# A change to a kernel

A Trainium2 kernel in raw Bass. Each change is traced through the code before it is run; then its result is given, and at the end why.

## The inputs

From the reference program:

~~~python
D_MODEL = 1024
BATCH = 1
SEQ = 256
DEPTH = 2
CHUNK = 64
QBLOCK = 128
HEAD_DIM = 64
N_GROUPS = 4
GROUP_HEADS = D_MODEL // (N_GROUPS * HEAD_DIM)
GROUP_WIDTH = GROUP_HEADS * HEAD_DIM
D_MIX = N_GROUPS * GROUP_WIDTH
IDX_HEADS = 8
IDX_DIM = 32
TOPK_MAX = 256
T5_BUCKETS = 32
T5_MAX_DIST = 128
Q_LORA = 192
KV_LORA = 128
MLA_NOPE = HEAD_DIM
MLA_ROPE = HEAD_DIM // 2
MLA_V = HEAD_DIM
ROPE_THETA = 10000.0
LEFT_CHUNKS = 8
MAX_REL = 256
N_EXPERTS = 64
TOP_K = 8
D_EXPERT = D_MODEL // 4
D_SHARED = D_EXPERT
ROUTED_SCALE = 2.5
ALPHA = (2 * DEPTH) ** 0.25
BETA = (8 * DEPTH) ** -0.25
LN_EPS = 1e-5
RMS_EPS = 1e-6
IN_SIZES = (3 * GROUP_WIDTH, GROUP_HEADS, 3 * GROUP_WIDTH, IDX_HEADS * IDX_DIM, IDX_DIM, IDX_HEADS,
            Q_LORA, KV_LORA, MLA_ROPE, 3 * GROUP_WIDTH)
IN_SPLITS = tuple(int(v) for v in np.cumsum(IN_SIZES)[:-1])
D_IN = sum(IN_SIZES)
kernel_name = 'hybrid_fox_dsa_mla_chunkband_moe_deepnorm'
_drawn_inputs = setup_inputs
def setup_inputs(seed: int = 0) -> dict:
    key = jax.random.key(seed)
    ks = jax.random.split(key, 20)
    def nrm(k, shape, scale):
        return jax.random.normal(k, shape, jnp.float32) * scale
    return {
        'x': nrm(ks[0], (BATCH, SEQ, D_MODEL), 1.0),
        'w_in': nrm(ks[1], (DEPTH, D_MODEL, D_IN), D_MODEL ** -0.5),
        'b_forget': jax.random.uniform(ks[2], (DEPTH, GROUP_HEADS), jnp.float32, 1.0, 4.0),
        'mla_q_norm': 1.0 + nrm(ks[3], (DEPTH, Q_LORA), 0.02),
        'mla_kv_norm': 1.0 + nrm(ks[4], (DEPTH, KV_LORA), 0.02),
        'w_mla_uq': nrm(ks[5], (DEPTH, Q_LORA, GROUP_HEADS * (MLA_NOPE + MLA_ROPE)), Q_LORA ** -0.5),
        'w_mla_ukv': nrm(ks[6], (DEPTH, KV_LORA, GROUP_HEADS * (MLA_NOPE + MLA_V)), KV_LORA ** -0.5),
        't5_rel_bias': nrm(ks[7], (T5_BUCKETS, GROUP_HEADS), 0.5),
        'chunk_rel_bias': nrm(ks[8], (DEPTH, GROUP_HEADS, 2 * MAX_REL + 1), 0.5),
        'w_out': nrm(ks[9], (DEPTH, D_MIX, D_MODEL), BETA * D_MIX ** -0.5),
        'ln1_g': 1.0 + nrm(ks[10], (DEPTH, D_MODEL), 0.02),
        'ln1_b': nrm(ks[11], (DEPTH, D_MODEL), 0.02),
        'w_router': nrm(ks[12], (DEPTH, D_MODEL, N_EXPERTS), D_MODEL ** -0.5),
        'router_bias': nrm(ks[13], (DEPTH, N_EXPERTS), 0.01),
        'w_exp_gu': nrm(ks[14], (DEPTH, N_EXPERTS, D_MODEL, 2 * D_EXPERT), D_MODEL ** -0.5),
        'w_exp_down': nrm(ks[15], (DEPTH, N_EXPERTS, D_EXPERT, D_MODEL), BETA * D_EXPERT ** -0.5),
        'w_sh_gu': nrm(ks[16], (DEPTH, D_MODEL, 2 * D_SHARED), D_MODEL ** -0.5),
        'w_sh_down': nrm(ks[17], (DEPTH, D_SHARED, D_MODEL), BETA * D_SHARED ** -0.5),
        'ln2_g': 1.0 + nrm(ks[18], (DEPTH, D_MODEL), 0.02),
        'ln2_b': nrm(ks[19], (DEPTH, D_MODEL), 0.02),
    }
def setup_inputs(seed=0):
    import zlib
    import numpy as np
    out = dict(_drawn_inputs(seed))
    spreads = {}
    factors = {'mla_q_norm': 8.0, 'mla_kv_norm': 8.0}
    for name, (base, spread) in spreads.items():
        noise = np.random.default_rng([zlib.crc32(name.encode()), seed]).standard_normal(out[name].shape)
        drawn = base * np.exp(spread * noise) if base else spread * noise
        out[name] = __import__('jax').numpy.asarray(drawn.astype(out[name].dtype))
    for name, factor in factors.items():
        out[name] = (out[name] * factor).astype(out[name].dtype)
    return out
~~~

## The kernel

This version passes the check below. Parts that the changes do not touch are left out, as marked.

~~~python
from contextlib import ExitStack
import concourse.bass as bass
from concourse import mybir
F32 = mybir.dt.float32
F32R = mybir.dt.float32r
ALU = mybir.AluOpType
ACT = mybir.ActivationFunctionType
AX_X = mybir.AxisListType.X
P = 128
BIG = -1e30
TAKEN = -3e38
LN_EPS = 1e-5
RMS_EPS = 1e-6
ROUTED_SCALE = 2.5
HANKEL = 384
def build(nc, x, w_in, b_forget, mla_q_norm, mla_kv_norm, w_mla_uq, w_mla_ukv, t5_rel_bias,
          chunk_rel_bias, w_out, ln1_g, ln1_b, w_router, router_bias, w_exp_gu, w_exp_down,
          w_sh_gu, w_sh_down, ln2_g, ln2_b, rope_tab, t5_onehot, ones_row, out):
    _, SEQ, D = x.shape
    DEPTH = w_in.shape[0]
    NE, FF = w_exp_gu.shape[1], w_exp_down.shape[2]
    NT = SEQ // P
    KC = D // P
    FC = FF // P
    NH = b_forget.shape[1]
    HD = D // 4 // NH
    GW = NH * HD
    CHUNK = 64
    IH, IDM = 8, 32
    NSEL = SEQ // 4
    QL, KVL = mla_q_norm.shape[1], mla_kv_norm.shape[1]
    NOPE, ROPE = 64, 32
    RH = ROPE // 2
    MQ = NOPE + ROPE
    ALPHA = float((2 * DEPTH) ** 0.25)
    assert (NT, KC, FC, NH, HD, GW) == (2, 8, 2, 4, 64, 256)
    FOX, DSA = 0, 3 * GW + NH
    IQ = DSA + 3 * GW
    IK = IQ + IH * IDM
    CQ = IK + IDM + IH
    CKV = CQ + QL
    BAND = CKV + KVL + ROPE
    UNITS = [(IQ, 256), (IK, 256), (CKV, 256), (FOX + 512, 256 + NH), (DSA, 256), (DSA + 256, 256),
             (DSA + 512, 256), (FOX, 256), (FOX + 256, 256), (BAND, 256), (BAND + 256, 256), (BAND + 512, 256)]
    LAST_JOB = [0, 2, 3, 5, 6, 7, 8, 9, 10, 11, 12, 13]
    NIN = len(UNITS)
    NOUT = D // 256
    NPRE = NIN + NOUT
    RING = 6
    SLOT_F = KC * (256 + NH)
    NX = NE + 1
    PAIRS = NE // 2
    def slot(k):
        return (k + RING - (NPRE + 3) % RING) % RING
    def fills(k):
        return sum(slot(j) == slot(k) for j in range(k))
    PER_SLOT = [fills(NPRE + 3 + s) + PAIRS for s in range(RING)]
    assert slot(NPRE + 3) == 0
    NJOBS, STEPS = 14, 8
    ctx = ExitStack()
    with ctx:
        at = [nc.sbuf_base + (-nc.sbuf_base) % 64]
        def sb(name, shape, dt=F32, where=None):
            cur = at if where is None else where
            size = 4
            for n in shape[1:]:
                size *= n
            t = nc.alloc_sbuf_tensor_at(name, shape, dt, offset=cur[0])
            cur[0] += size + (-size) % 32
            return t
        def sem(name):
            return ctx.enter_context(nc.semaphore(name))
        x_tok = sb("x_tok", [P, NT, D])
        x_hi = sb("x_hi", [P, KC, SEQ], F32R)
        x_lo = sb("x_lo", [P, KC, SEQ], F32R)
# ... lines 76 to 91 left out
        w_hi_odd = sb("w_hi_odd", [P, KC * (256 + NH)], F32R, where=rope_base)
# ... lines 93 to 106 left out
        t5_w = sb("t5_w", [32, NH])
        raw_r = sb("raw_r", [P, RING, SLOT_F], F32R, where=list(at))
        raw = sb("raw", [P, RING, SLOT_F])
        shared_base = at[0]
        gu_hi = sb("gu_hi", [P, 2, KC, 2 * FF], F32R)
        gu_lo = sb("gu_lo", [P, 2, KC, 2 * FF], F32R)
        dn_hi = sb("dn_hi", [P, 2, FC, D], F32R)
        dn_lo = sb("dn_lo", [P, 2, FC, D], F32R)
        shared_end = at[0]
        assert shared_end <= nc.sbuf_usable_end, (shared_end, nc.sbuf_usable_end)
        w = [shared_base]
        w2 = [shared_base + KC * 2 * FF * 4]
        w_hi_even = sb("w_hi_even", [P, KC * 256], F32R, where=list(w2))
        x_t = sb("x_t", [P, KC, SEQ], where=w2)
        mixed_t = sb("mixed_t", [P, KC, SEQ], where=w2)
        iq_t = sb("iq_t", [P, 2, SEQ], where=w)
        ik_t = sb("ik_t", [P, SEQ], where=w)
        qk_t = {g: (sb(f"{g}_q_t", [P, 2, SEQ], where=w), sb(f"{g}_k_t", [P, 2, SEQ], where=w))
                for g in ("fox", "dsa", "band")}
        assert w[0] <= shared_base + KC * 2 * FF * 4
        w = w2
        v_tok = {g: sb(f"{g}_v", [P, NT, GW], where=w) for g in ("fox", "dsa", "mla", "band")}
        mq_t = sb("mq_t", [MQ, NH, SEQ], where=w)
        mk_t = sb("mk_t", [MQ, NH, SEQ], where=w)
# ... lines 131 to 171 left out
        ps = ctx.enter_context(nc.psum_tensor("ps", [P, 8, 512], F32))
        t5_dram = nc.dram_tensor("t5_by_distance", (NH, HANKEL), F32, kind="Internal").ap()
        gates_dram = nc.dram_tensor("gates_by_expert", (NE, SEQ), F32, kind="Internal").ap()
        x_loaded = sem("x_loaded")
        consts_loaded = sem("consts_loaded")
        pool_step = sem("pool_step")
        consts_built = sem("consts_built")
        t5_ps = sem("t5_ps")
        t5_sb = sem("t5_sb")
        t5_stored = sem("t5_stored")
        t5_loaded = sem("t5_loaded")
        raw_loaded = [sem(f"raw_loaded{s}") for s in range(RING)]
        params_loaded = sem("params_loaded")
        ln2_loaded = sem("ln2_loaded")
        PARAMS = 13
        PER = {}
        START = {}
        def layer_sem(name, n, start=0):
            s = sem(name)
            PER[s], START[s] = n, start
            return s
        split_done = layer_sem("split_done", 3 * NX, 1)
        hi_done = layer_sem("hi_done", 3 * NX)
        var_ready = layer_sem("var_ready", 1 + 2 * NT)
        root_ready = layer_sem("root_ready", 1 + 2 * NT)
        bias_ready = layer_sem("bias_ready", 1)
        xt_ps = layer_sem("xt_ps", 4)
        xt_hi_sb = layer_sem("xt_hi_sb", 4)
        xt_sb = layer_sem("xt_sb", 4)
        w_hi_ready = layer_sem("w_hi_ready", 2 * NIN)
        w_lo_ready = layer_sem("w_lo_ready", 2 * NIN)
        job_ps = layer_sem("job_ps", NJOBS)
        job_sb = layer_sem("job_sb", NJOBS)
        idx_ps = layer_sem("idx_ps", NT)
        relu_sb = layer_sem("relu_sb", NT)
        latent_ready = layer_sem("latent_ready", 1)
        latent_ps = layer_sem("latent_ps", 1)
        latent_sb = layer_sem("latent_sb", 1)
        f_exp_ready = layer_sem("f_exp_ready", 1)
        f_one_ready = layer_sem("f_one_ready", 1)
# ... lines 212 to 223 left out
        mla_t_sb = layer_sem("mla_t_sb", 1)
        qk_ps = layer_sem("qk_ps", STEPS)
        max_ready = layer_sem("max_ready", STEPS)
        exp_done = layer_sem("exp_done", STEPS)
        probs_ready = layer_sem("probs_ready", STEPS)
        probs_t_ps = layer_sem("probs_t_ps", STEPS)
        probs_t_sb = layer_sem("probs_t_sb", STEPS)
        pv_ps = layer_sem("pv_ps", STEPS)
        pv_sb = layer_sem("pv_sb", STEPS)
        outproj_ps = layer_sem("outproj_ps", NOUT + 1)
        x_mid = layer_sem("x_mid", NT)
        xt2_ps = layer_sem("xt2_ps", 4)
        x_hi_sb = layer_sem("x_hi_sb", 4)
        xt2_sb = layer_sem("xt2_sb", 4)
        x_t_sb = layer_sem("x_t_sb", 1)
        router_ps = layer_sem("router_ps", 1)
        scores_ready = layer_sem("scores_ready", 1)
        gates_ready = layer_sem("gates_ready", 1)
        gates_t_ps = layer_sem("gates_t_ps", 1)
# ... lines 243 to 250 left out
        x_next = layer_sem("x_next", NT, NT)
        x_stored = sem("x_stored")
        def done(layer, s, k):
            return layer * PER[s] + k + START[s]
        def unit_loaded(layer, k, extra=0):
            s = slot(k)
            return raw_loaded[s], layer * (16 * PER_SLOT[s]) + extra + 16 * (fills(k) + 1)
        def slot_count(layer, n, s):
            before = PER_SLOT[s] - PAIRS
            if isinstance(n, int) and n == 0:
                return layer * (16 * PER_SLOT[s]) + 16 * before
            return layer * (16 * PER_SLOT[s]) + (n - s // 3 - 1) * 8 + 16 * (before + 1)
        def read(sp, layer, k):
            if k < NIN:
                sp.wait_ge(job_ps, done(layer, job_ps, LAST_JOB[k] + 1))
            else:
                sp.wait_ge(outproj_ps, done(layer, outproj_ps, k - NIN + 2))
        def w_in_unit(layer, k):
            c0, n = UNITS[k]
            return w_in[layer, :, c0:c0 + n].rearrange("(p c) n -> p c n", c=KC)
        def in_slot(k, n, ring=raw):
            return ring[:, slot(k), 0:KC * n].rearrange("p (c n) -> p c n", c=KC)
        def high_part(k):
            n = UNITS[k][1]
            return (w_hi_odd if k % 2 else w_hi_even)[:, 0:KC * n].rearrange("p (c n) -> p c n", c=KC)
        def expert_units(e, s0):
            return [raw[:, s0 + u, 0:4 * 2 * FF].rearrange("p (c n) -> p c n", c=4) for u in range(2)] \
                + [raw[:, s0 + 2, 0:FC * D].rearrange("p (c n) -> p c n", c=FC)]
        def expert_sources(gu, down):
            gu3 = gu.rearrange("(p c) n -> p c n", c=KC)
            return [gu3[:, 0:4, :], gu3[:, 4:8, :], down.rearrange("(c p) n -> p c n", p=P)]
        GROUPS = [("dsa", 1), ("band", 3), ("fox", 0), ("mla", 2)]
        PLAN = [(g, place, t) for g, place in GROUPS for t in (1, 0)]
        def qk_out(i, t):
            wd = P * (t + 1)
            return ps[:, 2 * (i % 2):2 * (i % 2) + 2, 0:2 * wd].rearrange("p r (h s) -> p r h s", h=2)
        prog = ctx.enter_context(nc.Block())
        @prog.sync
        def _(sp):
            for t in range(NT):
                sp.dma_start(x_tok[:, t, :], x[0, t * P:(t + 1) * P, :]).then_inc(x_loaded, 16)
            sp.dma_start(rope_cs[:], rope_tab.rearrange("(t p) a r -> p t a r", p=P)).then_inc(consts_loaded, 16)
            with sp.Fori(0, DEPTH) as layer:
                sp.lower_ap_dma(w_in_unit(layer, 7))
                for k in range(NPRE + 3):
                    if k == RING:
                        sp.wait_ge(x_next, done(layer, x_next, 0))
                        sp.wait_ge(t5_stored, 16)
                        sp.dma_start(t5_hankel[:], bass.AP(t5_dram.tensor, 0, [[1, P], [HANKEL, NH], [1, SEQ]]))\
                            .then_inc(params_loaded, 16)
                    if k < RING:
                        sp.wait_ge(split_done, done(layer, split_done, 0))
                    else:
                        read(sp, layer, k - RING)
                    if k < NIN:
                        n = UNITS[k][1]
                        sp.dma_start(in_slot(k, n), w_in_unit(layer, k)).then_inc(raw_loaded[slot(k)], 16)
                    elif k < NPRE:
                        c0 = 256 * (k - NIN)
                        sp.dma_start(in_slot(k, 256),
                                     w_out[layer, :, c0:c0 + 256].rearrange("(c p) n -> p c n", p=P))\
                            .then_inc(raw_loaded[slot(k)], 16)
                    else:
                        u = k - NPRE
                        sp.dma_start(expert_units(0, slot(NPRE))[u], expert_sources(w_sh_gu[layer], w_sh_down[layer])[u])\
                            .then_inc(raw_loaded[slot(k)], 16)
                for s in range(RING):
                    k = NPRE + 3 + s - RING
                    if k < NPRE:
                        read(sp, layer, k)
                    else:
                        sp.wait_ge(split_done, done(layer, split_done, k - NPRE + 1))
                    e = s // 3
                    sp.dma_start(expert_units(0, 3 * e)[s % 3],
                                 expert_sources(w_exp_gu[layer, e], w_exp_down[layer, e])[s % 3])\
                        .then_inc(raw_loaded[s], 16)
                sp.wait_ge(x_mid, done(layer, x_mid, NT))
                sp.dma_start(ln_g[:], ln2_g[layer].partition_broadcast(P)).then_inc(ln2_loaded, 16)
                sp.dma_start(ln_b[:], ln2_b[layer].partition_broadcast(P)).then_inc(ln2_loaded, 16)
                with sp.Fori(1, PAIRS) as pair:
                    for s in range(RING):
                        sp.wait_ge(split_done, done(layer, split_done, pair * RING + (3 - RING + s + 1)))
                        e = s // 3
                        sp.dma_start(expert_units(0, 3 * e)[s % 3],
                                     expert_sources(w_exp_gu[layer, pair * 2 + e], w_exp_down[layer, pair * 2 + e])[s % 3])\
                            .then_inc(raw_loaded[s], 16)
            sp.wait_ge(x_next, done(DEPTH, x_next, 0))
            for t in range(NT):
                sp.dma_start(out[0, t * P:(t + 1) * P, :], x_tok[:, t, :]).then_inc(x_stored, 16)
            sp.wait_ge(x_stored, 16 * NT)
        @prog.gpsimd
        def _(pool):
            pool.memset(ident[:], 0.0).then_inc(pool_step, 1)
            pool.memset(causal[:], 0.0).then_inc(pool_step, 1)
            pool.memset(block[:], 0.0).then_inc(pool_step, 1)
            pool.memset(head_rows[:], 0.0).then_inc(pool_step, 1)
            pool.wait_ge(pool_step, 4)
            pool.affine_select(out=ident[:], in_=ident[:], compare_op=ALU.not_equal, fill=1.0, base=0,
                               pattern=[[-1, P]], channel_multiplier=1).then_inc(consts_built, 1)
            pool.affine_select(out=causal[:], in_=causal[:], compare_op=ALU.is_ge, fill=BIG, base=P,
                               pattern=[[-1, SEQ]], channel_multiplier=1).then_inc(consts_built, 1)
            pool.memset(block[0:CHUNK, SEQ - CHUNK:SEQ], BIG).then_inc(consts_built, 1)
            pool.affine_select(out=head_rows[:], in_=head_rows[:], compare_op=ALU.not_equal, fill=1.0, base=0,
                               pattern=[[-1, NH], [0, P]], channel_multiplier=1).then_inc(consts_built, 1)
            with pool.Fori(0, DEPTH) as layer:
                for k in range(NIN):
                    for half in range(2):
                        chunks = slice(4 * half, 4 * half + 4)
                        pool.wait_ge(w_hi_ready, done(layer, w_hi_ready, 2 * k + half + 1))
                        pool.tensor_tensor(in_slot(k, UNITS[k][1], raw_r)[:, chunks, :], in_slot(k, UNITS[k][1])[:, chunks, :],
                                           high_part(k)[:, chunks, :], ALU.subtract).then_inc(w_lo_ready, 1)
        @prog.tensor
        def _(pe):
            pe.wait_ge(t5_loaded, 32)
            nc.tensor.matmul(ps[0:NH, 7, 0:HANKEL], t5_w[:], t5_hot[:], start=True, stop=True).then_inc(t5_ps, 1)
            pe.wait_ge(consts_built, 4)
            pe.wait_ge(x_loaded, 16 * NT)
            pe.wait_ge(t5_sb, 1)
            def transpose_x(layer, bank, tile_ready, before, signal):
                for t in range(NT):
                    pe.wait_ge(tile_ready, done(layer, tile_ready, before + t))
                    for b in range(4):
                        for c in (2 * b, 2 * b + 1):
                            o = SEQ * (c % 2) + P * t
                            last = nc.tensor.transpose(ps[:, bank + b, o:o + P], x_tok[:, t, c:D:KC], ident[:])
                        if t == NT - 1:
                            last.then_inc(signal, 1)
            def three(o, layer, k, token, feature, n, transposed, first):
                wh, wl = high_part(k), in_slot(k, UNITS[k][1], raw_r)
                for c in range(KC):
                    if first and c % 4 == 0:
                        pe.wait_ge(w_lo_ready, done(layer, w_lo_ready, 2 * k + c // 4 + 1))
                    if k == 0 and c % 2 == 0:
                        pe.wait_ge(xt_sb, done(layer, xt_sb, c // 2 + 1))
                    xh, xl = x_hi[:, c, token], x_lo[:, c, token]
                    h, l = wh[:, c, feature:feature + n], wl[:, c, feature:feature + n]
                    for i, (a, b) in enumerate(((h, xh), (h, xl), (l, xh)) if transposed else ((xh, h), (xl, h), (xh, l))):
                        last = nc.tensor.matmul(o, a, b, start=(c == 0 and i == 0), stop=(c == KC - 1 and i == 2))
                return last
            def columns(o, layer, k, c0, n, first):
                return three(o, layer, k, slice(0, SEQ), c0, n, True, first)
            def rows(o, layer, k):
                for t in range(NT):
                    last = three(o[:, t * 256:(t + 1) * 256], layer, k, slice(t * P, (t + 1) * P), 0, 256, False, t == 0)
                return last
            for s in (gu_done, down_done):
                pe.sem_inc(s, 1)
            with pe.Fori(0, DEPTH) as layer:
                def job(j):
                    if j >= 4:
                        pe.wait_ge(job_sb, done(layer, job_sb, j - 3))
                    return ps[:, 4 + j % 4, :]
                def project_t(j, k):
                    o = job(j)
                    columns(o[:, 0:SEQ], layer, k, 0, P, True)
                    columns(o[:, SEQ:2 * SEQ], layer, k, P, P, False).then_inc(job_ps, 1)
                def project_rows(j, k):
                    rows(job(j), layer, k).then_inc(job_ps, 1)
                def index_dots(t):
                    wd = P * (t + 1)
                    for h in range(IH):
                        r, i = h % 4, h // 4
                        last = nc.tensor.matmul(ps[:, r, i * wd:(i + 1) * wd],
                                                iq_t[IDM * r:IDM * (r + 1), i, t * P:(t + 1) * P],
                                                ik_t[IDM * r:IDM * (r + 1), 0:wd], start=True, stop=True)
                    last.then_inc(idx_ps, 1)
                transpose_x(layer, 0, x_next, 1 - NT, xt_ps)
                project_t(0, 0)
                columns(job(1)[0:IDM, 0:SEQ], layer, 1, 0, IDM, True).then_inc(job_ps, 1)
                project_rows(2, 1)
                project_rows(3, 2)
                project_rows(4, 3)
                columns(job(5)[0:NH, 0:SEQ], layer, 3, GW, NH, False).then_inc(job_ps, 1)
                index_dots(1)
                project_t(6, 4)
# ... lines 426 to 475 left out
                pe.wait_ge(mla_t_sb, done(layer, mla_t_sb, 1))
                pe.wait_ge(job_sb, done(layer, job_sb, NJOBS))
                def query_key(i):
                    g, _, t = PLAN[i]
# ... lines 480 to 490 left out
                def transpose_probs(i):
                    t = PLAN[i][2]
                    pe.wait_ge(probs_ready, done(layer, probs_ready, i + 1))
                    if i >= 1:
                        pe.wait_ge(probs_t_sb, done(layer, probs_t_sb, i))
                    for s in range(t + 1):
                        for h in range(NH):
                            last = nc.tensor.transpose(ps[:, 4 + s, h * P:(h + 1) * P],
                                                       probs[:, i % 2, h, s * P:(s + 1) * P], ident[:])
                    last.then_inc(probs_t_ps, 1)
                def values(i):
                    g, _, t = PLAN[i]
                    pe.wait_ge(probs_t_sb, done(layer, probs_t_sb, i + 1))
                    if i >= 2:
                        pe.wait_ge(pv_sb, done(layer, pv_sb, i - 1))
                    for h in range(NH):
                        r0 = HD * (h % 2)
                        for s in range(t + 1):
                            last = nc.tensor.matmul(ps[r0:r0 + HD, 6 + i % 2, (h // 2) * P:(h // 2 + 1) * P],
                                                    v_tok[g][:, s, h * HD:(h + 1) * HD],
                                                    probs_t[:, i % 2, s, 2 * (h % 2) + h // 2, :],
                                                    start=(s == 0), stop=(s == t))
                    last.then_inc(pv_ps, 1)
                query_key(0)
                query_key(1)
                for i in range(STEPS):
                    if i + 2 < STEPS:
                        query_key(i + 2)
                    transpose_probs(i)
                    if i >= 1:
                        values(i - 1)
                values(STEPS - 1)
                pe.wait_ge(pv_sb, done(layer, pv_sb, STEPS))
                for t in range(NT):
                    for u in range(NOUT):
                        if t == 0:
                            s, n = unit_loaded(layer, NIN + u)
                            pe.wait_ge(s, n)
                        wt = in_slot(NIN + u, 256)
                        for c in range(KC):
                            last = nc.tensor.matmul(ps[:, 2 * t + u // 2, 256 * (u % 2):256 * (u % 2 + 1)],
                                                    mixed_t[:, c, t * P:(t + 1) * P], wt[:, c, :],
                                                    start=(c == 0), stop=(c == KC - 1))
                        if t == 1 or u == NOUT - 1:
                            last.then_inc(outproj_ps, 1)
                transpose_x(layer, 4, x_mid, 1, xt2_ps)
                def gate_up(n, b, part=range(2 * FC), first=False):
                    for f in part:
                        o = ps[:, 2 * b + f // 2, SEQ * (f % 2):SEQ * (f % 2 + 1)]
                        for c in range(KC):
                            if f == 0 and c % 4 == 0:
                                pe.wait_ge(split_done, done(layer, split_done, n * 3 + (1 + c // 4)))
                            if f == 0 and first and c % 2 == 0:
                                pe.wait_ge(xt2_sb, done(layer, xt2_sb, c // 2 + 1))
                            hi, lo = gu_hi[:, b, c, f * P:(f + 1) * P], gu_lo[:, b, c, f * P:(f + 1) * P]
                            nc.tensor.matmul(o, hi, x_hi[:, c, :], start=(c == 0), stop=False)
                            nc.tensor.matmul(o, hi, x_lo[:, c, :], start=False, stop=False)
                            last = nc.tensor.matmul(o, lo, x_hi[:, c, :], start=False, stop=(c == KC - 1))
                    if f == 2 * FC - 1:
                        last.then_inc(gu_done, 1)
                def down(n, b, final=False):
                    pe.wait_ge(a_ready, done(layer, a_ready, n + 1))
                    pe.wait_ge(split_done, done(layer, split_done, n * 3 + 3))
                    for t in range(NT):
                        for half in range(2):
                            o = ps[:, 4 + 2 * t + half, :]
                            for c in range(FC):
                                ah, al = a_hi[:, b, c, t * P:(t + 1) * P], a_lo[:, b, c, t * P:(t + 1) * P]
# ... lines 559 to 573 left out
                pe.wait_ge(gates_ready, done(layer, gates_ready, 1))
                nc.tensor.transpose(ps[0:NT * NE, 3, 0:P], scores[:].rearrange("p t n -> p (t n)"), ident[:])\
                    .then_inc(gates_t_ps, 1)
                for b in range(2 * NT):
                    if b == 2 * NT - 1:
                        pe.wait_ge(gates_t_sb, done(layer, gates_t_sb, 1))
                    last = nc.tensor.matmul(ps[:, 4 + b, :], zeros[:], x_hi[:, 0:2, :], start=True, stop=False,
                                            skip_group_check=True)
                last.then_inc(down_done, 1)
# ... lines 583 to 588 left out
        @prog.scalar
        def _(act):
            act.dma_start(t5_hot[:], t5_onehot).then_inc(t5_loaded, 16)
            act.dma_start(t5_w[:], t5_rel_bias).then_inc(t5_loaded, 16)
            act.wait_ge(t5_ps, 1)
            nc.scalar.copy(t5_row[:], ps[0:NH, 7, 0:HANKEL]).then_inc(t5_sb, 1)
            act.wait_ge(t5_sb, 1)
            act.dma_start(t5_dram, t5_row[:]).then_inc(t5_stored, 16)
            with act.Fori(0, DEPTH) as layer:
                def split_in(k):
                    s, n = unit_loaded(layer, k)
                    act.wait_ge(s, n)
                    for half in range(2):
                        chunks = slice(4 * half, 4 * half + 4)
                        nc.scalar.copy(high_part(k)[:, chunks, :], in_slot(k, UNITS[k][1])[:, chunks, :]).then_inc(w_hi_ready, 1)
                act.wait_ge(gu_done, done(layer, gu_done, 0))
                split_in(0)
                for b in range(4):
                    act.wait_ge(xt_ps, done(layer, xt_ps, b + 1))
                    nc.scalar.copy(x_hi[:, 2 * b:2 * b + 2, :].rearrange("p c t -> p (c t)"), ps[:, b, :]).then_inc(xt_hi_sb, 1)
                split_in(1)
                act.wait_ge(x_next, done(layer, x_next, 0))
                REL = chunk_rel_bias.shape[2]
                first = REL // 2 - (P - 1)
                for dst, src in (
                        (w_uq[:, 0, :], w_mla_uq[layer, 0:P, :]),
                        (w_uq[0:QL - P, 1, :], w_mla_uq[layer, P:QL, :]),
                        (w_ukv[:], w_mla_ukv[layer].rearrange("k (h n) -> k h n", h=NH)),
                        (hankel[:], bass.AP(chunk_rel_bias.tensor, layer * (NH * REL) + first, [[1, P], [REL, NH], [1, SEQ]])),
                        (b_f[:], b_forget[layer].rearrange("(h a) -> h a", a=1)),
                        (q_gain[:, 0, :], mla_q_norm[layer, 0:P].rearrange("(k a) -> k a", a=1)),
                        (q_gain[0:QL - P, 1, :], mla_q_norm[layer, P:QL].rearrange("(k a) -> k a", a=1)),
                        (kv_gain[:], mla_kv_norm[layer].rearrange("(k a) -> k a", a=1)),
                        (w_rt[:], w_router[layer].rearrange("(p c) n -> p c n", c=KC)),
                        (rt_bias[:], router_bias[layer].partition_broadcast(P)),
                        (ln_g[:], ln1_g[layer].partition_broadcast(P)),
                        (ln_b[:], ln1_b[layer].partition_broadcast(P))):
                    act.dma_start(dst, src).then_inc(params_loaded, 16)
                act.dma_start(gate_bc[:, 0, :], ones_row.partition_broadcast(P)).then_inc(gate_loaded[0], 16)
                def bank(j):
                    act.wait_ge(job_ps, done(layer, job_ps, j + 1))
                    if j in LAST_JOB and LAST_JOB.index(j) + 2 < NIN:
                        split_in(LAST_JOB.index(j) + 2)
                    return ps[:, 4 + j % 4, :]
                nc.scalar.copy(iq_t[:].rearrange("p a t -> p (a t)"), bank(0)).then_inc(job_sb, 1)
                o = bank(1)
                for r in range(4):
                    last = nc.scalar.copy(ik_t[IDM * r:IDM * (r + 1), :], o[0:IDM, 0:SEQ])
                last.then_inc(job_sb, 1)
                o = bank(2).rearrange("p (t n) -> p t n", t=NT)[:, :, IDM:IDM + IH + QL]
                nc.scalar.mul(iw[:], o[:, :, 0:IH], float(IH ** -0.5 * IDM ** -0.5))
                nc.scalar.copy(cq_tok[:], o[:, :, IH:])
                for t in range(NT):
                    if t:
# ... lines 643 to 645 left out
                o = bank(3).rearrange("p (t n) -> p t n", t=NT)[:, :, 0:KVL + ROPE]
                nc.scalar.copy(ckv_tok[:], o)
                for t in range(NT):
                    act.drain()
# ... lines 650 to 652 left out
                nc.scalar.activation(rms[:], rms[:], ACT.Sqrt).then_inc(root_ready, 1)
                nc.scalar.copy(v_tok["fox"][:].rearrange("p t n -> p (t n)"), bank(4)).then_inc(job_sb, 1)
                act.wait_ge(params_loaded, (layer + 1) * 16 * PARAMS)
                o = bank(5)[0:NH, 0:SEQ]
                nc.scalar.activation(f_abs[:], o, ACT.Abs, bias=b_f[:])
                nc.scalar.activation(f_z[:], o, ACT.Identity, bias=b_f[:]).then_inc(job_sb, 1)
                def relus(t, dst):
                    act.wait_ge(idx_ps, done(layer, idx_ps, 2 - t))
                    wd = P * (t + 1)
                    for r in range(4):
                        last = nc.scalar.activation(dst[:, r:IH:4, :], ps[:, r, 0:2 * wd].rearrange("p (i s) -> p i s", i=2),
                                                    ACT.Relu)
                    last.then_inc(relu_sb, 1)
                act.wait_ge(bias_ready, done(layer, bias_ready, 1))
                relus(1, relu1)
                nc.scalar.mul(qk_t["dsa"][0][:].rearrange("p a t -> p (a t)"), bank(6), HD ** -0.5).then_inc(job_sb, 1)
                nc.scalar.copy(qk_t["dsa"][1][:].rearrange("p a t -> p (a t)"), bank(7)).then_inc(job_sb, 1)
                act.drain()
                nc.scalar.activation(f_abs[:], f_abs[:], ACT.Exp, scale=-1.0).then_inc(f_exp_ready, 1)
                relus(0, relu0)
                nc.scalar.copy(v_tok["dsa"][:].rearrange("p t n -> p (t n)"), bank(8)).then_inc(job_sb, 1)
                act.wait_ge(f_one_ready, done(layer, f_one_ready, 1))
                nc.scalar.activation(f_abs[:], f_abs[:], ACT.Ln).then_inc(f_log_ready, 1)
# ... lines 676 to 678 left out
                nc.scalar.mul(ckv_t[:], ps[:, 0, SEQ:2 * SEQ], kv_gain[:]).then_inc(latent_sb, 1)
                nc.scalar.mul(qk_t["fox"][0][:].rearrange("p a t -> p (a t)"), bank(9), HD ** -0.5).then_inc(job_sb, 1)
                nc.scalar.copy(qk_t["fox"][1][:].rearrange("p a t -> p (a t)"), bank(10)).then_inc(job_sb, 1)
                act.wait_ge(mla_q_ps, done(layer, mla_q_ps, 1))
                for t in range(NT):
# ... lines 684 to 688 left out
                last.then_inc(mla_kn_sb, 1)
                nc.scalar.mul(qk_t["band"][0][:].rearrange("p a t -> p (a t)"), bank(11), HD ** -0.5).then_inc(job_sb, 1)
                act.wait_ge(mla_v_ps, done(layer, mla_v_ps, 1))
                nc.scalar.copy(v_tok["mla"][:].rearrange("p t n -> p (t n)"), ps[:, 0, :]).then_inc(mla_v_sb, 1)
                nc.scalar.copy(qk_t["band"][1][:].rearrange("p a t -> p (a t)"), bank(12)).then_inc(job_sb, 1)
                act.wait_ge(mla_t_ps, done(layer, mla_t_ps, 1))
                for t in range(NT):
# ... lines 696 to 698 left out
                last.then_inc(mla_t_sb, 1)
                nc.scalar.copy(v_tok["band"][:].rearrange("p t n -> p (t n)"), bank(13)).then_inc(job_sb, 1)
                for i in range(STEPS + 2):
                    if i < STEPS:
                        t = PLAN[i][2]
                        act.wait_ge(max_ready, done(layer, max_ready, i + 1))
                        if i >= 2:
# ... lines 706 to 710 left out
                        last.then_inc(exp_done, 1)
                    if 1 <= i <= STEPS:
                        j = i - 1
                        act.wait_ge(probs_t_ps, done(layer, probs_t_ps, j + 1))
                        if j >= 2:
                            act.wait_ge(pv_ps, done(layer, pv_ps, j - 1))
                        for s in range(PLAN[j][2] + 1):
                            last = nc.scalar.copy(probs_t[:, j % 2, s].rearrange("p h q -> p (h q)"), ps[:, 4 + s, :])
                        last.then_inc(probs_t_sb, 1)
                    if i >= 2:
                        j = i - 2
                        _, place, t = PLAN[j]
                        act.wait_ge(pv_ps, done(layer, pv_ps, j + 1))
                        nc.scalar.copy(mixed_t[:, 2 * place:2 * place + 2, t * P:(t + 1) * P],
                                       ps[:, 6 + j % 2, 0:2 * P].rearrange("p (a q) -> p a q", a=2)).then_inc(pv_sb, 1)
                def split_hi(n, u, b, s):
                    act.wait_ge(raw_loaded[s], slot_count(layer, n, s))
                    src = raw[:, s, 0:2048]
                    if u < 2:
                        dst = gu_hi[:, b, 4 * u:4 * u + 4, :].rearrange("p c n -> p (c n)")
                    else:
                        dst = dn_hi[:, b].rearrange("p c n -> p (c n)")
                    nc.scalar.copy(dst, src).then_inc(hi_done, 1)
                for u in range(2):
                    split_hi(0, u, 0, slot(NPRE + u))
                for t in range(NT):
                    act.wait_ge(var_ready, done(layer, var_ready, 2 + t))
                    nc.scalar.activation(rstd[:, t, :], rstd[:, t, :], ACT.Sqrt).then_inc(root_ready, 1)
                for b in range(4):
                    act.wait_ge(xt2_ps, done(layer, xt2_ps, b + 1))
                    nc.scalar.copy(x_hi[:, 2 * b:2 * b + 2, :].rearrange("p c t -> p (c t)"), ps[:, 4 + b, :]).then_inc(x_hi_sb, 1)
                for b in range(4):
                    act.wait_ge(xt2_sb, done(layer, xt2_sb, b + 1))
                    last = nc.scalar.copy(x_t[:, 2 * b:2 * b + 2, :].rearrange("p c t -> p (c t)"), ps[:, 4 + b, :])
                last.then_inc(x_t_sb, 1)
                act.wait_ge(router_ps, done(layer, router_ps, 1))
# ... lines 747 to 757 left out
                def silus(n, b):
                    act.wait_ge(gu_done, done(layer, gu_done, n + 1))
                    act.wait_ge(a_ready, done(layer, a_ready, n))
                    nc.scalar.activation(silu[:].rearrange("p c t -> p (c t)"), ps[:, 2 * b, :], ACT.Silu).then_inc(silu_done, 1)
                def expert_step(n, b, e, ahead=True):
                    silus(n, b)
                    act.wait_ge(gates_stored, done(layer, gates_stored, 16))
                    act.dma_start(gate_bc[:, 1 - b, :], gates_dram[e].partition_broadcast(P))\
                        .then_inc(gate_loaded[1 - b], 16)
                    act.wait_ge(down_done, done(layer, down_done, n + 1))
                    split_hi(n + 1, 2, 1 - b, 3 * b + 2)
                    if ahead:
                        for u in range(2):
                            split_hi(n + 2, u, b, 3 * (1 - b) + u)
# ... lines 772 to 781 left out
        def _(dve):
# ... lines 783 to 802 left out
            with dve.Fori(0, DEPTH) as layer:
# ... lines 804 to 828 left out
                def index_scores(t, relu):
                    dve.wait_ge(relu_sb, done(layer, relu_sb, 2 - t))
                    wd = P * (t + 1)
                    nc.vector.tensor_scalar(drop[t][:], relu[:, 0, :], iw[:, t, 0:1], None, ALU.mult)
                    for h in range(1, IH):
                        dve.drain()
                        nc.vector.scalar_tensor_tensor(drop[t][:], relu[:, h, :], iw[:, t, h:h + 1], drop[t][:],
                                                       ALU.mult, ALU.add)
                    dve.drain()
                    nc.vector.memset(drop[t][0:CHUNK, wd - CHUNK:wd], BIG)
                def mark_top(t, rounds):
                    for _ in range(rounds):
                        dve.drain()
                        nc.vector.max(idx_top[:], drop[t][:])
                        dve.drain()
                        nc.vector.match_replace(drop[t][:], idx_top[:], drop[t][:], TAKEN)
                def keep_top(t, rounds):
                    mark_top(t, rounds)
                    dve.drain()
                    nc.vector.tensor_scalar(drop[t][:], drop[t][:], TAKEN, BIG, ALU.not_equal, ALU.mult)
# ... lines 849 to 852 left out
                dve.wait_ge(f_log_ready, done(layer, f_log_ready, 1))
                nc.vector.tensor_tensor_scan(decay[:], f_abs[:], f_neg[:], 0.0, ALU.add, ALU.subtract).then_inc(decay_ready, 1)
                ROUNDS = NSEL // 8
                mark_top(1, ROUNDS // 2)
# ... lines 857 to 888 left out
                for i in range(STEPS + 1):
# ... lines 890 to 903 left out
                            nc.vector.tensor_tensor(dst, src, (band_bias if g == "band" else t5_bias)[:, :, :, SEQ - wd:SEQ],
                                                    ALU.add)
# ... lines 906 to 910 left out
                    if i >= 1:
# ... lines 912 to 917 left out
                        nc.vector.tensor_tensor(pr, pr, row_inv[:, j % 2, :].unsqueeze(2).to_broadcast([P, NH, wd]),
                                                ALU.mult).then_inc(probs_ready, 1)
                def split_lo(n, u, b, s):
                    dve.wait_ge(hi_done, done(layer, hi_done, n * 3 + (u + 1)))
                    src = raw[:, s, 0:2048]
                    if u < 2:
                        hi, lo = (v[:, b, 4 * u:4 * u + 4, :].rearrange("p c n -> p (c n)") for v in (gu_hi, gu_lo))
                    else:
                        hi, lo = (v[:, b].rearrange("p c n -> p (c n)") for v in (dn_hi, dn_lo))
                    nc.vector.tensor_tensor(lo, src, hi, ALU.subtract).then_inc(split_done, 1)
                for u in range(2):
                    split_lo(0, u, 0, slot(NPRE + u))
# ... lines 930 to 959 left out
                def gate(n, b):
# ... lines 961 to 970 left out
                    dve.drain()
                    nc.vector.tensor_tensor(a_lo[:, b], gated[:], a_hi[:, b], ALU.subtract).then_inc(a_ready, 1)
                split_lo(0, 2, 0, slot(NPRE + 2))
                for u in range(2):
                    split_lo(1, u, 1, u)
                def expert_step(n, b, loads, ahead=True):
                    dve.wait_ge(gate_loaded[b], done(layer, gate_loaded[b], loads * 16))
                    gate(n, b)
                    split_lo(n + 1, 2, 1 - b, 3 * b + 2)
                    if ahead:
                        for u in range(2):
                            split_lo(n + 2, u, b, 3 * (1 - b) + u)
# ... lines 983 to 996 left out
_INS = ["x", "w_in", "b_forget", "mla_q_norm", "mla_kv_norm", "w_mla_uq", "w_mla_ukv", "t5_rel_bias",
        "chunk_rel_bias", "w_out", "ln1_g", "ln1_b", "w_router", "router_bias", "w_exp_gu", "w_exp_down",
        "w_sh_gu", "w_sh_down", "ln2_g", "ln2_b"]
def _rope_table(seq, half):
    import numpy as np
    f32 = np.float32
    inv = f32(10000.0) ** (-np.arange(half, dtype=f32) / f32(half))
    ang = np.arange(seq, dtype=f32)[:, None] * inv[None, :]
    return np.stack([np.cos(ang), np.sin(ang)], axis=1).astype(f32)
def _t5_onehot(buckets, seq, width):
    import math
    import numpy as np
    rel = 127 - np.arange(width)
    half = buckets // 2
    exact = half // 2
    n = np.abs(rel)
    f32 = np.float32
    large = exact + (np.log(np.maximum(n, 1).astype(f32) / f32(exact)) / f32(math.log(128 / exact))
                     * f32(half - exact)).astype(np.int32)
    bucket = np.where(rel > 0, half, 0) + np.where(n < exact, n, np.minimum(large, half - 1))
    return (np.arange(buckets)[:, None] == bucket[None, :]).astype(f32)
def kernel(**inputs):
# ... lines 1019 to 1028 left out
    for name, a in given.items():
        arrays[f"in_{name}_dram"] = a
        args.append(nc.dram_tensor(f"in_{name}_dram", a.shape, _mybir.dt.from_np(a.dtype), kind="ExternalInput").ap())
    args.append(nc.dram_tensor("out_0_dram", given["x"].shape, F32, kind="ExternalOutput").ap())
# ... lines 1033 to 1036 left out
~~~

## The check

Each version is built for the chip and then run in the instruction-level simulator with its race detector on. The run must end, and the outputs must be finite and agree with the reference within bounds. A version can fail by a data race, a semaphore race, a deadlock, NaN or inf, wrong values, a read of memory that it has not written, or a refusal by the build. The simulator fills memory that was never written with NaN and refuses most reads of bytes that still belong to an earlier tile. The race detector takes semaphore waits and drains, with what follows from them, as order. Queue order serves between TensorE's matmuls and transposes, except in the row-tile case below; on another engine it does not order a compute instruction's write after an earlier compute instruction's read, whatever the distance. It also counts as data races, when nothing orders them, two engines on one PSUM bank and 32-partition quadrant, reads included; two matmuls from different row tiles of one tiling mode into one bank and quadrant; and two Pool instructions in which different Q7 cores both read or both write the same 16 partitions, the cores being counted from each operand's start partition. A wait on an engine's compute instruction covers its earlier compute instructions. Most reads of SBUF or PSUM bytes last written under another tensor's name are refused, padding included.

## Change 1, to the kernel above

~~~diff
--- before.py
+++ after.py
@@ -117,6 +117,7 @@
         w = [shared_base]
         w2 = [shared_base + KC * 2 * FF * 4]
         w_hi_even = sb("w_hi_even", [P, KC * 256], F32R, where=list(w2))
+        w_hi_late = sb("w_hi_late", [P, 2, KC * 256], F32R, where=[shared_base + 3 * KC * 2 * FF * 4])
         x_t = sb("x_t", [P, KC, SEQ], where=w2)
         mixed_t = sb("mixed_t", [P, KC, SEQ], where=w2)
         iq_t = sb("iq_t", [P, 2, SEQ], where=w)
@@ -198,8 +199,8 @@
         xt_ps = layer_sem("xt_ps", 4)
         xt_hi_sb = layer_sem("xt_hi_sb", 4)
         xt_sb = layer_sem("xt_sb", 4)
-        w_hi_ready = layer_sem("w_hi_ready", 2 * NIN)
-        w_lo_ready = layer_sem("w_lo_ready", 2 * NIN)
+        w_hi_ready = layer_sem("w_hi_ready", 2 * NPRE)
+        w_lo_ready = layer_sem("w_lo_ready", 2 * NPRE)
         job_ps = layer_sem("job_ps", NJOBS)
         job_sb = layer_sem("job_sb", NJOBS)
         idx_ps = layer_sem("idx_ps", NT)
@@ -230,6 +231,7 @@
         probs_t_sb = layer_sem("probs_t_sb", STEPS)
         pv_ps = layer_sem("pv_ps", STEPS)
         pv_sb = layer_sem("pv_sb", STEPS)
+        mixed_lo_sb = layer_sem("mixed_lo_sb", STEPS)
         outproj_ps = layer_sem("outproj_ps", NOUT + 1)
         x_mid = layer_sem("x_mid", NT)
         xt2_ps = layer_sem("xt2_ps", 4)
@@ -270,17 +272,22 @@
             return w_in[layer, :, c0:c0 + n].rearrange("(p c) n -> p c n", c=KC)
         def in_slot(k, n, ring=raw):
             return ring[:, slot(k), 0:KC * n].rearrange("p (c n) -> p c n", c=KC)
+        def width(k):
+            return UNITS[k][1] if k < NIN else 256
         def high_part(k):
-            n = UNITS[k][1]
-            return (w_hi_odd if k % 2 else w_hi_even)[:, 0:KC * n].rearrange("p (c n) -> p c n", c=KC)
+            flat = w_hi_late[:, k % 2] if k >= NIN + 2 else w_hi_odd if k % 2 else w_hi_even
+            return flat[:, 0:KC * width(k)].rearrange("p (c n) -> p c n", c=KC)
+        def half_of(k, half):
+            chunks = slice(4 * half, 4 * half + 4)
+            return [v[:, chunks, :] for v in (in_slot(k, width(k)), high_part(k), in_slot(k, width(k), raw_r))]
         def expert_units(e, s0):
             return [raw[:, s0 + u, 0:4 * 2 * FF].rearrange("p (c n) -> p c n", c=4) for u in range(2)] \
                 + [raw[:, s0 + 2, 0:FC * D].rearrange("p (c n) -> p c n", c=FC)]
         def expert_sources(gu, down):
             gu3 = gu.rearrange("(p c) n -> p c n", c=KC)
             return [gu3[:, 0:4, :], gu3[:, 4:8, :], down.rearrange("(c p) n -> p c n", p=P)]
-        GROUPS = [("dsa", 1), ("band", 3), ("fox", 0), ("mla", 2)]
-        PLAN = [(g, place, t) for g, place in GROUPS for t in (1, 0)]
+        GROUPS = [("fox", 0), ("band", 3), ("mla", 2), ("dsa", 1)]
+        PLAN = [(g, place, t) for g, place in GROUPS for t in range(NT)]
         def qk_out(i, t):
             wd = P * (t + 1)
             return ps[:, 2 * (i % 2):2 * (i % 2) + 2, 0:2 * wd].rearrange("p r (h s) -> p r h s", h=2)
@@ -353,12 +360,30 @@
             pool.affine_select(out=head_rows[:], in_=head_rows[:], compare_op=ALU.not_equal, fill=1.0, base=0,
                                pattern=[[-1, NH], [0, P]], channel_multiplier=1).then_inc(consts_built, 1)
             with pool.Fori(0, DEPTH) as layer:
+                def split_lo(k):
+                    for half in range(2):
+                        full, hi, lo = half_of(k, half)
+                        pool.wait_ge(w_hi_ready, done(layer, w_hi_ready, 2 * k + half + 1))
+                        pool.tensor_tensor(lo, full, hi, ALU.subtract).then_inc(w_lo_ready, 1)
                 for k in range(NIN):
-                    for half in range(2):
-                        chunks = slice(4 * half, 4 * half + 4)
-                        pool.wait_ge(w_hi_ready, done(layer, w_hi_ready, 2 * k + half + 1))
-                        pool.tensor_tensor(in_slot(k, UNITS[k][1], raw_r)[:, chunks, :], in_slot(k, UNITS[k][1])[:, chunks, :],
-                                           high_part(k)[:, chunks, :], ALU.subtract).then_inc(w_lo_ready, 1)
+                    split_lo(k)
+                for i in range(STEPS):
+                    if i < 2:
+                        k = NIN + i
+                        s, n = unit_loaded(layer, k)
+                        pool.wait_ge(s, n)
+                        pool.wait_ge(job_ps, done(layer, job_ps, NJOBS))
+                        for half in range(2):
+                            full, hi, _ = half_of(k, half)
+                            pool.tensor_copy(hi, full).then_inc(w_hi_ready, 1)
+                        split_lo(k)
+                    _, place, t = PLAN[i]
+                    part = slice(2 * place, 2 * place + 2), slice(t * P, (t + 1) * P)
+                    pool.wait_ge(pv_sb, done(layer, pv_sb, i + 1))
+                    pool.tensor_tensor(x_lo[:, part[0], part[1]], mixed_t[:, part[0], part[1]], x_hi[:, part[0], part[1]],
+                                       ALU.subtract).then_inc(mixed_lo_sb, 1)
+                for k in range(NIN + 2, NPRE):
+                    split_lo(k)
         @prog.tensor
         def _(pe):
             pe.wait_ge(t5_loaded, 32)
@@ -376,7 +401,7 @@
                         if t == NT - 1:
                             last.then_inc(signal, 1)
             def three(o, layer, k, token, feature, n, transposed, first):
-                wh, wl = high_part(k), in_slot(k, UNITS[k][1], raw_r)
+                wh, wl = high_part(k), in_slot(k, width(k), raw_r)
                 for c in range(KC):
                     if first and c % 4 == 0:
                         pe.wait_ge(w_lo_ready, done(layer, w_lo_ready, 2 * k + c // 4 + 1))
@@ -520,17 +545,11 @@
                     if i >= 1:
                         values(i - 1)
                 values(STEPS - 1)
-                pe.wait_ge(pv_sb, done(layer, pv_sb, STEPS))
+                pe.wait_ge(mixed_lo_sb, done(layer, mixed_lo_sb, STEPS))
                 for t in range(NT):
                     for u in range(NOUT):
-                        if t == 0:
-                            s, n = unit_loaded(layer, NIN + u)
-                            pe.wait_ge(s, n)
-                        wt = in_slot(NIN + u, 256)
-                        for c in range(KC):
-                            last = nc.tensor.matmul(ps[:, 2 * t + u // 2, 256 * (u % 2):256 * (u % 2 + 1)],
-                                                    mixed_t[:, c, t * P:(t + 1) * P], wt[:, c, :],
-                                                    start=(c == 0), stop=(c == KC - 1))
+                        last = three(ps[:, 2 * t + u // 2, 256 * (u % 2):256 * (u % 2 + 1)], layer, NIN + u,
+                                     slice(t * P, (t + 1) * P), 0, 256, False, t == 0)
                         if t == 1 or u == NOUT - 1:
                             last.then_inc(outproj_ps, 1)
                 transpose_x(layer, 4, x_mid, 1, xt2_ps)
@@ -595,18 +614,18 @@
             act.wait_ge(t5_sb, 1)
             act.dma_start(t5_dram, t5_row[:]).then_inc(t5_stored, 16)
             with act.Fori(0, DEPTH) as layer:
-                def split_in(k):
+                def split_pre(k):
                     s, n = unit_loaded(layer, k)
                     act.wait_ge(s, n)
                     for half in range(2):
-                        chunks = slice(4 * half, 4 * half + 4)
-                        nc.scalar.copy(high_part(k)[:, chunks, :], in_slot(k, UNITS[k][1])[:, chunks, :]).then_inc(w_hi_ready, 1)
+                        full, hi, _ = half_of(k, half)
+                        nc.scalar.copy(hi, full).then_inc(w_hi_ready, 1)
                 act.wait_ge(gu_done, done(layer, gu_done, 0))
-                split_in(0)
+                split_pre(0)
                 for b in range(4):
                     act.wait_ge(xt_ps, done(layer, xt_ps, b + 1))
                     nc.scalar.copy(x_hi[:, 2 * b:2 * b + 2, :].rearrange("p c t -> p (c t)"), ps[:, b, :]).then_inc(xt_hi_sb, 1)
-                split_in(1)
+                split_pre(1)
                 act.wait_ge(x_next, done(layer, x_next, 0))
                 REL = chunk_rel_bias.shape[2]
                 first = REL // 2 - (P - 1)
@@ -628,7 +647,7 @@
                 def bank(j):
                     act.wait_ge(job_ps, done(layer, job_ps, j + 1))
                     if j in LAST_JOB and LAST_JOB.index(j) + 2 < NIN:
-                        split_in(LAST_JOB.index(j) + 2)
+                        split_pre(LAST_JOB.index(j) + 2)
                     return ps[:, 4 + j % 4, :]
                 nc.scalar.copy(iq_t[:].rearrange("p a t -> p (a t)"), bank(0)).then_inc(job_sb, 1)
                 o = bank(1)
@@ -721,8 +740,11 @@
                         j = i - 2
                         _, place, t = PLAN[j]
                         act.wait_ge(pv_ps, done(layer, pv_ps, j + 1))
-                        nc.scalar.copy(mixed_t[:, 2 * place:2 * place + 2, t * P:(t + 1) * P],
-                                       ps[:, 6 + j % 2, 0:2 * P].rearrange("p (a q) -> p a q", a=2)).then_inc(pv_sb, 1)
+                        o = ps[:, 6 + j % 2, 0:2 * P].rearrange("p (a q) -> p a q", a=2)
+                        nc.scalar.copy(mixed_t[:, 2 * place:2 * place + 2, t * P:(t + 1) * P], o)
+                        nc.scalar.copy(x_hi[:, 2 * place:2 * place + 2, t * P:(t + 1) * P], o).then_inc(pv_sb, 1)
+                for k in range(NIN + 2, NPRE):
+                    split_pre(k)
                 def split_hi(n, u, b, s):
                     act.wait_ge(raw_loaded[s], slot_count(layer, n, s))
                     src = raw[:, s, 0:2048]
~~~

### Trace

1. The diff, in order.
 - New `w_hi_late`, two 8192-byte halves at `shared_base + 3 * KC * 2 * FF * 4`.
 - `w_hi_ready` and `w_lo_ready` go from 24 to 32 counts per layer; new `mixed_lo_sb` with 8.
 - `width`, `high_part`, `half_of`: units 12 to 15 get high parts; 12 uses `w_hi_even`, 13 `w_hi_odd`, 14 and 15 `w_hi_late`.
 - `GROUPS`/`PLAN`: fox, band, mla, dsa, each with t = 0 then 1.
 - Pool: `split_lo` for 0..11, then in the step loop high and low parts of 12 and 13, and `x_lo` of the mixed heads; then low parts of 14 and 15.
 - PE: `three` uses `width`; the output projection uses `three` and waits on `mixed_lo_sb`; the `unit_loaded` waits leave with the old block.
 - Scalar: `split_in` becomes `split_pre`; an added copy of mixed into `x_hi`; `split_pre` for 14 and 15 after the steps.

2. Addresses relative to `shared_base`. `gu_hi` is 0..32768, `gu_lo` 32768..65536, `dn_hi` to 81920, `dn_lo` to 98304. `w_hi_even` and `x_t` are at 16384..24576, `mixed_t` 24576..32768, the four `v_tok` 32768..40960, `mq_t` to 45056, `mk_t` to 49152. `w_hi_late` is 49152..65536: it starts exactly at the end of `mk_t`, covers `gu_lo[:, 1]`, and ends inside the reserved area. It may alias tensors in lines 131 to 171, which are left out. No space is added.

3. Does a write of `w_hi_late` hit a live attention buffer? Scalar writes it after its loop, whose last trip (i = 9) waits `pv_ps` at 8. That count follows all PE value matmuls, which follow `probs_t_sb` and `probs_ready` for step 7. Step scratch is therefore finished. `gu_lo[:, 1]` is written by `split_lo(1, u, 1, u)` on Vector, printed after `gate`; the waits between are in left-out lines 930 to 959, but the router stage depends on `x_mid`, which depends on the projection. Nothing printed shows a conflict.

4. Does writing `x_hi` in the steps overtake projection reads? Scalar's first such copy follows `pv_ps` 1. PE issued that after `pe.wait_ge(job_sb, done(layer, job_sb, NJOBS))`, and job 13 reached `job_sb` only after its `job_ps`. All reads of the projected `x_hi`, `x_lo` are complete. Pool's `x_lo` write waits `pv_sb` i + 1, attached to the second copy, and a wait covers Scalar's earlier `mixed_t` copy. Place and token slices are disjoint by step, so all 8 chunks by 256 tokens are filled. Closed.

5. Are Pool's high parts of 12 and 13 safe? For 12 it waits `unit_loaded` and `job_ps` 14, so PE's last read of `w_hi_even` (unit 10) is over. For 13 it has also passed `pv_sb` 1. The left-out lines define what else shares `rope_base`; PE starts the steps after `mla_t_sb`, so the MLA work precedes `pv_sb` 1. `tensor_copy` is a legal Pool operation on SBUF; no PSUM operand is involved.

6. Are the raw slots held long enough? `three` reads `raw_r` and the high part, so the raw data is replaced in place by Pool's subtract. SP refills unit k's slot after `outproj_ps` at k − NIN + 2: unit 12 needs 2, and increments arrive at t = 0, u = 3 (1), then t = 1, u = 0 (2). The t = 1 matmul is the last reader. Closed.
 The removed `unit_loaded` waits on PE are replaced by `w_lo_ready` 2k + 1 and 2k + 2, raised by Pool only, in order: 25..32 for units 12..15. The `pv_sb` wait on PE is implied by `mixed_lo_sb` 8.

7. PSUM in the projection. Output banks are 2t + u // 2, as before. Two 256-column groups sit in one bank, one after the other, each finishing before the next begins; the first-matmul clear of the Trainium skill's PSUM page clears bits and leaves the finished group's data. Bank 0 to 3 readers from the scores finish before `pv_ps` 8. Closed.

8. Does the reversed `PLAN` break a count? `transpose_probs(i)` writes banks 4..4 + t and waits `probs_t_sb` i; `values(i)` reads s ≤ t, which Scalar copied. Step 0 with t = 0 fills only s = 0 and reads only s = 0. Parts of `query_key` and of the Vector step loop are left out, so their dependence on group order cannot be judged.

9. `w_hi_ready` now has two incrementing engines. Counts in layer 0: Scalar's units 0..11 give 1..24. Pool's `pool.tensor_copy(hi, full).then_inc(w_hi_ready, 1)` is meant to give 25, 26 (unit 12) and 27, 28 (unit 13). Scalar's `split_pre(14)` and `split_pre(15)` are meant to give 29..32. Question: can Scalar's unit 14 increment arrive before Pool's unit 12 or 13 increments?
 Scalar's conditions before `split_pre(14)` are `pv_ps` 8 and `unit_loaded` of 14. The DMA of 14 is issued after `read(sp, layer, 8)`, that is `job_ps` 11; SP's later issues up to k = 17 need no more than `job_ps` 14. None involves Pool's units 12 or 13.

10. Does `pv_ps` 8 depend on Pool another way? In the printed lines PE's steps wait on `probs_ready` (Vector), `probs_t_sb` and `pv_sb` (Scalar); Scalar's on `max_ready`, `probs_t_ps`, `pv_ps`. PE first waits on `mixed_lo_sb` after `values(STEPS - 1)`. The new Pool semaphore has no other wait, and the diff adds no wait to the left-out step lines. `w_lo_ready` for units 0..11 is consumed before the steps, ahead of Pool's unit 12 work. So all eight steps can finish while Pool is still copying unit 12 or 13; nothing holds Scalar back.

11. Consequence at Pool's `pool.wait_ge(w_hi_ready, done(layer, w_hi_ready, 2 * k + half + 1))`. For k = 12, half 0 the value is 25. Pool's first copy can meet it, and so can Scalar's unit 14 copy. If Scalar's comes first, Pool's subtract is released before its own copy landed. For k = 13 the same holds at 27 and 28, and for k = 14 at 29 the count mixes both engines. The per-instruction wait matters, since the Trainium skill's GPSIMD page warns that consecutive Pool instructions are not a barrier between its cores.
 A typical schedule finishes Pool's unit 12 long before step 7, but the order comes from timing only; unit 13 even starts after `pv_sb` 1. The detector works from waits and drains, not elapsed time, so these increments stay unordered.

12. Weighing. Addresses, slot refills, `x_hi`/`x_lo` and PSUM close. The fault is `w_hi_ready`, raised by Pool and Scalar with no wait between the Pool increments 25..28 and Scalar's 29..32, in both layers on every schedule. A resulting data race would be reached through the same ambiguous wait, so it is the lesser description. The forecast is a semaphore race; the remaining doubt lies in the left-out step lines possibly carrying an order.

Verdict before the run: it fails with a semaphore race (chance of passing: 10 in 100).

### Result

The version failed with a semaphore race.

~~~text
SemaphoreRace: Activation (I-2799) increments semaphore 124:w_hi_ready from 28 to 29 and is not ordered after Pool (I-594)'s wait for it >= 25, which can be met by Pool (I-589) (incremented it to 25) and also by this update: on hardware the wait may pass after either.
~~~

## Trying a fix

Steps 9 to 11 found this: I-2799 is Scalar's first unit 14 copy, raising 28 to 29; I-594 is Pool's unit 12 wait for 25, and I-589 its own copy. Scalar must wait for `w_lo_ready` 28, which follows Pool's waits for 25 to 28.

~~~diff
--- before.py
+++ after.py
@@ -744,4 +744,5 @@
                         nc.scalar.copy(mixed_t[:, 2 * place:2 * place + 2, t * P:(t + 1) * P], o)
                         nc.scalar.copy(x_hi[:, 2 * place:2 * place + 2, t * P:(t + 1) * P], o).then_inc(pv_sb, 1)
+                act.wait_ge(w_lo_ready, done(layer, w_lo_ready, 2 * (NIN + 2)))
                 for k in range(NIN + 2, NPRE):
                     split_pre(k)
~~~

Pool alone raises `w_lo_ready`, and its 28th count follows the last unit 13 subtract, so Scalar's 29 to 32 come after every ambiguous wait. No cycle appears: Pool needs only `job_ps` 14, loaded units and `pv_sb` 1 to get there. Layer 1 adds 32 to each count of `w_hi_ready` and `w_lo_ready`. The remaining risk is a hidden conflict with left-out buffers at `rope_base` or under `w_hi_late`, or with the reordered steps; a pass is more likely than not. Chance of passing: 72 in 100.

The patched version passed the check.

The run confirms that the one added wait removes the race and shows no second fault under the check; the patched version was not run on a chip. It cures the fault, and gives up Scalar's freedom to start unit 14 before Pool's unit 13 subtract.

"Scalar must wait for `w_lo_ready` 28" is too strong: `mixed_lo_sb` 2 would order it too. "Pool needs only" omits its `w_hi_ready` waits, which earlier copies meet.

## Why change 1 failed

The message reports a breach of this rule: an increment that a wait does not count, but that could also meet it, has to be ordered after that wait, or after the increments that it counted. Before the change Scalar alone raised `w_hi_ready`, so its own order sufficed.

On a chip (not run), an early pass needs Scalar to finish attention before Pool's copy. Pool's subtract would follow its copy on the same cores and partitions, while the skill's GPSIMD page warns only of different cores; harm is unclear. Waits from 29 still showed, even in the failing version, that the Scalar copy they guard had landed, since Pool adds at most four.

The trace in hindsight. The forecast was right. Steps 9 to 11 decided it: two incrementers, the value 25, and no path from Pool's unit 12 work to `pv_ps` 8.

Step 11 errs in "The per-instruction wait matters, since" the GPSIMD page warns about consecutive Pool instructions: that warning concerns a different core, whereas copy and subtract both start at partition 0 and span 128 partitions, so each core reads its own share.

Steps 3, 5, 8 and 10 lean on left-out lines. The result settles the doubt about a hidden order that step 12 states. The patched version keeps every address and the `PLAN` of change 1 and passed, which settles the doubts of 5 and 8 for this check. For step 3 it does so with Scalar's unit 14 copy held behind Pool's unit 13 subtract. Step 8 also calls `PLAN` reversed: only t is, while the groups come in a new order that is not the reverse.

To carry over. When a change lets a second engine increment a counting semaphore, check for each wait on it whether the other engine's increments that the wait does not count, but that could also meet it, are ordered after that wait or after the increments that it counts; if not, add a wait that orders them, or give that engine its own semaphore and renumber the counts.
